# A change to a kernel

A Trainium2 kernel in raw Bass. Each change is traced through the code before it is run; then its result is given, and at the end why.

## The inputs

From the reference program:

~~~python
D_MODEL = 1024
BATCH = 1
SEQ = 512
DEPTH = 2
GRID_W = 64
CTX_LEN = 256
CHUNK = 64
GLA_HEADS = 4
GLA_DK = 64
GLA_DV = 128
GLA_GATE_RANK = 16
GLA_GATE_TAU = 16.0
ATT_Q_HEADS = 8
ATT_KV_HEADS = 2
ATT_HEAD_DIM = 64
ATT_GROUP = ATT_Q_HEADS // ATT_KV_HEADS
ROPE_AXIS_DIM = ATT_HEAD_DIM // 2
ROPE_THETA = 10000.0
Q_BLOCK = 128
HGRN_HEADS = 8
HGRN_DF = 128
HGRN_DV = D_MODEL // HGRN_HEADS
D_FF = ((8 * D_MODEL + 3 * 256 - 1) // (3 * 256)) * 256
EVEN_SIZES = (GLA_HEADS * GLA_DK, GLA_HEADS * GLA_DK, GLA_HEADS * GLA_DV, GLA_HEADS * GLA_DV, 2 * GLA_GATE_RANK,
              ATT_Q_HEADS * ATT_HEAD_DIM, ATT_KV_HEADS * ATT_HEAD_DIM, ATT_KV_HEADS * ATT_HEAD_DIM)
ODD_SIZES = (HGRN_HEADS * HGRN_DF,) * 3 + (HGRN_HEADS * HGRN_DV,) * 2
EVEN_MIX = GLA_HEADS * GLA_DV + ATT_Q_HEADS * ATT_HEAD_DIM
ODD_MIX = HGRN_HEADS * HGRN_DV
DEPTH_2 = 1
N_BRANCHES = 2
EPS = 1e-6
F32 = jnp.float32
DN_HEADS = 8
DN_DK = 128
DN_DV = 128
DN_CONV = 5
DN_CHUNK = 64
def setup_inputs(seed=0):
    out = dict(first_inputs(seed))
    for name, value in second_inputs(seed + 1).items():
        if name != "x":
            out[name + "_2"] = value
    return out
def setup_inputs(seed=0):
    import zlib
    import numpy as np
    out = dict(_drawn_inputs(seed))
    spreads = {}
    factors = {'norm_post_mix': 2.925,
     'norm_pre_ffn': 2.74,
     'norm_post_ffn': 3.254,
     'gla_b_gate': 5.496,
     'gla_out_norm': 4.129,
     'att_q_norm': 8.0,
     'att_k_norm': 8.0,
     'hgrn_lower_bounds': 8.0,
     'hgrn_out_norm': 4.314,
     'ctx_2': 3.491,
     'ada_b_2': 3.054,
     'norm1_g_2': 7.563,
     'norm2_g_2': 4.283,
     'dn_norm_g_2': 8.0,
     'q_a_norm_g_2': 8.0,
     'kv_a_norm_g_2': 8.0,
     'q_norm_g_2': 8.0,
     'k_norm_g_2': 8.0}
    for name, (base, spread) in spreads.items():
        noise = np.random.default_rng([zlib.crc32(name.encode()), seed]).standard_normal(out[name].shape)
        drawn = base * np.exp(spread * noise) if base else spread * noise
        out[name] = jnp.asarray(drawn.astype(out[name].dtype))
    for name, factor in factors.items():
        out[name] = (out[name] * factor).astype(out[name].dtype)
    return out
~~~

## The kernel

This version passes the check below. Parts that the changes do not touch are left out, as marked.

~~~python
import contextlib
import concourse.bass as bass
from concourse import mybir
F32 = mybir.dt.float32
U32 = mybir.dt.uint32
ALU = mybir.AluOpType
ACT = mybir.ActivationFunctionType
AX = mybir.AxisListType
P = 128
D = 1024
KD = D // P
CTX, LAT = 256, 512
N_TOK = CTX + LAT
TILES = N_TOK // P
CTX_TILES = CTX // P
# ... lines 16 to 53 left out
        self.sc, self.row, self.b0, self.b1 = sc, row, b0, b1
        self.w = w.rearrange("(p k) n -> p k n", p=P)
        self.bias = bias.rearrange("(a b g c) -> g a b c", a=1, b=12, g=MOD_GROUPS)
        self.mod = mod.rearrange("r (b g c) -> g r b c", b=12, g=MOD_GROUPS)
def columns(w, tiles, width=512, rows="(p k) n -> p k n", first=0, end=None):
# ... lines 59 to 61 left out
def linear(nc, tag, xT, kt, jobs, out, function, width=512, ring=3):
    jobs = list(jobs)
    tiles = max(len(job[3]) for job in jobs)
    units = [(j, i) for j, job in enumerate(jobs) for i in range(len(job[3]))]
    ends = [sum(len(job[3]) for job in jobs[:j + 1]) for j in range(len(jobs))]
    with (
        nc.sbuf_tensor(f"{tag}_w", [P, ring, kt, width], F32) as wt,
        nc.sbuf_tensor(f"{tag}_stage", [P, 2, tiles, width], F32) as stage,
        nc.psum_tensor(f"{tag}_ps", [P, 8, 512], F32) as ps,
        phase(nc, tag, f"w_in*{2 * ring}", "mm_done", "taken", "stored*2") as (block, S),
    ):
        halves = ((0, kt // 2), (kt // 2, kt))
        out_v = out.rearrange("(m p) n -> p m n", p=P)
        def store(sp, j):
            v, c, wd, its = jobs[j]
# ... lines 77 to 93 left out
        def _(pe):
            for u, (j, i) in enumerate(units):
                wd, t = jobs[j][2], jobs[j][3][i][0]
# ... lines 97 to 105 left out
        def _(act):
            for u, (j, i) in enumerate(units):
                c, wd = jobs[j][1:3]
# ... lines 109 to 124 left out
        ident = sb("ident", P)
# ... lines 126 to 131 left out
        ps = stack.enter_context(nc.psum_tensor(f"{tag}_ps", [P, 8, 512], F32))
        block, S = stack.enter_context(phase(nc, tag, "cond_in", "ident_in", f"x_in*{TILES}", f"w_in*{blocks}", "bias_in", "gain_in", "tables_in", "cond_exp", "cond_own", "cond_done",
                                             "squared", "mean_done", "root_done", "r_done", "xn_done", "turned_a", "turned_d", "taken_a", "taken_d",
                                             "mod_mm", "mod_out", "stored", "cols_in", "mul_done", "hT_a", "hT_d"))
# ... lines 136 to 236 left out
def closing(nc, tag, xT, kt, jobs, x, y, hT, ident, gate, norm, tile0=0, width=512, ring=3, before=None, token0=0, readout=None):
    mod_g, gate_at, gain = gate
    gain_n, mod_n, shift_at, scale_at = norm
    jobs = list(jobs)
    tiles = list(range(tile0, TILES))
# ... lines 242 to 248 left out
    with contextlib.ExitStack() as stack:
# ... lines 250 to 268 left out
        ps = stack.enter_context(nc.psum_tensor(f"{tag}_ps", [P, 8, 512], F32))
        block, S = stack.enter_context(phase(nc, tag, f"w_in*{2 * ring}", "gates_in", "cols_in", "before_in", "gate_done", "mul_done", "mm_done", "squared", "yg_done", "mean_done", "root_done",
                                             "r1_done", "x_done", "x_squared", "x_mean", "x_root", "r2_done", "xn_done", "turned_a", "turned_d", "taken_a", "taken_d", "head_done",
                                             "gain_o_in", "o_squared", "o_sum", "o_mean", "o_root", "o_r", "o_scaled", "o_silu", "o_gate", "o_done", "o_turned", "o_taken_a", "o_taken_d"))
# ... lines 273 to 278 left out
        order = extra + tiles
        nth = {t: n for n, t in enumerate(order)}
        @block.sync
        def _(sp):
            def weights(j):
                v, c, wd, _ = jobs[j]
# ... lines 285 to 306 left out
        def _(pe):
            def turn(t):
                n = nth[t]
                pe.wait_ge(S["xn_done"], n + 1)
                for half, (turned, taken) in enumerate(((S["turned_a"], S["taken_a"]), (S["turned_d"], S["taken_d"]))):
                    pe.wait_ge(taken, n)
                    for k in range(4):
                        mm = nc.tensor.transpose(ps[:, BANKS + half, k * P:(k + 1) * P], y[:, t, 4 * half + k::KD], ident)
                    mm.then_inc(turned, 1)
# ... lines 316 to 419 left out
        def _(dve):
# ... lines 421 to 425 left out
            def normed(t):
# ... lines 427 to 523 left out
def gate_up(nc, tag, hT, w_gate, w_up, hid, tok0, room, mod=None):
# ... lines 525 to 527 left out
    half = KD // 2
# ... lines 529 to 533 left out
    after, left = [], n_mod
# ... lines 535 to 543 left out
    with contextlib.ExitStack() as stack:
# ... lines 545 to 547 left out
        sums = room[:, 0:2 * 4 * half * P].rearrange("p (n s k f) -> p n s k f", n=2, s=4, k=half)
# ... lines 549 to 552 left out
        more = room[:, 2 * 4 * half * P:][:, 0:5 * span].rearrange("p (q n) -> p q n", q=5)
# ... lines 554 to 560 left out
        ps = stack.enter_context(nc.psum_tensor(f"{tag}_ps", [P, 8, 512], F32))
        block, S = stack.enter_context(phase(nc, tag, "w_in*4", "mod_in*2", "bias_in", "t1_done", "t2_done", "t3_done", "t4_done", "s1_done", "s3_done", "s2_done", "s4_done",
                                             "product", "p1_kept", "p2_taken", "p3_taken", "p4_taken", "p5_taken", "p6_taken", "p7_taken", "c22_made", "silu_done", "hid_made",
                                             "mod_mm", "mod_out", "mod_stored"))
        c11_made, c12_made, c21_made, c22_made = S["p2_taken"], S["p3_taken"], S["p4_taken"], S["c22_made"]
        taken = {1: S["p1_kept"], 2: S["p2_taken"], 3: S["p3_taken"], 4: S["p4_taken"], 5: S["p5_taken"], 6: S["p6_taken"], 7: S["p7_taken"]}
# ... lines 567 to 730 left out
        half = 1 << level
        same = a // (2 * half) == b // (2 * half)
# ... lines 733 to 737 left out
GLA_HEADS, GLA_DK, GLA_DV, GLA_RANK, GLA_TAU = 4, 64, 128, 16, 16.0
ATT_HEADS, ATT_KV, ATT_DH = 8, 2, 64
# ... lines 740 to 748 left out
def even_mixer(nc, tag, hT, w_in, w_gate, b_gate, o, og, second, raw, av, cst, ident):
    N, PAIRS, DK = N_TOK, GLA_HEADS // 2, GLA_DK
# ... lines 751 to 758 left out
    units, slots, dense = [], [], []
# ... lines 760 to 768 left out
        tiles = ((0, 1, 2), (3, 4))[n]
# ... lines 770 to 806 left out
        at, out = 0, {}
# ... lines 808 to 813 left out
    with contextlib.ExitStack() as stack:
# ... lines 815 to 824 left out
        bias = sb("bias", 2, PAIRS)
# ... lines 826 to 828 left out
        ps = stack.enter_context(nc.psum_tensor(f"{tag}_ps", [P, 8, 512], F32))
        block, S = stack.enter_context(phase(nc, tag, f"w_in*{ring}", "const_in", "cleared", "mm_done", "evac", "min_done", "log_done", "g_done",
                                             "a_ready", "k_ready", "k_mixed", "q_mixed", "k_scaled", "q_scaled", "t_done", "score", "placed",
                                             "turned", "kd_done", "ds_mm", "state_done", "out_mm", "o_done"))
# ... lines 833 to 865 left out
        def _(pe):
# ... lines 867 to 869 left out
            def quarter(u, q):
# ... lines 871 to 892 left out
                if what == "tokens":
                    wd = sum(c[1] for c in slots[j][3])
# ... lines 895 to 904 left out
                else:
                    pieces = (0, 1) if what == "qk" else [i - n for i in t]
# ... lines 907 to 939 left out
            def turn(p, b):
                if b == 0:
                    pe.wait_ge(S["k_scaled"], LEVELS * (p + 1))
                    pe.wait_ge(S["placed"], 32 * (p + 1))
                k2 = both(p % 2, SET_K, N)
                for n, (i, d) in enumerate(batch(b)):
                    c = turn_order[d][i]
                    mm = nc.tensor.transpose(ps[:, turn_bank[b], n * P:(n + 1) * P], k2[:, d, c * P:(c + 1) * P], ident)
                mm.then_inc(S["turned"], 1)
# ... lines 949 to 993 left out
        def _(act):
            def out(dst, src, scale=1.0):
                nc.scalar.activation(dst, src, ACT.Copy, scale=scale).then_inc(S["evac"], 1)
            def evacuate(u):
# ... lines 998 to 1000 left out
                lat, ctx = ps[:, bank, 0:LAT], ps[:, bank, 0:CTX]
# ... lines 1002 to 1085 left out
        def _(dve):
# ... lines 1087 to 1109 left out
            def scale(p, level):
# ... lines 1111 to 1169 left out
            for p in range(-1, PAIRS):
                for x, quarters in pace(p).items():
                    if p >= 0:
# ... lines 1173 to 1176 left out
                        elif x < 8:
                            scale(p, x - 1)
# ... lines 1179 to 1186 left out
            finish(PAIRS - 1)
def even_attention(nc, tag, raw, av, hT, scan, scan_gain, q_gain, k_gain, I, ident, mods, tokens):
    DH, N = ATT_DH, N_TOK
    oT = hT[:, 4:, :]
    SH = GLA_HEADS
    SW = SH * GLA_DV
    PAIRS, KEY = ATT_HEADS // 2, ATT_HEADS // 2
    scale = DH ** -0.5
    order = [2, 3, 4, 5, 0, 1]
# ... lines 1196 to 1201 stand in the diff
        for m in range(3 if t >= CTX_TILES else 1):
            jobs.append((u, m, "dve" if t >= CTX_TILES and m == 0 else "act"))
    jobs_through, dve_jobs, act_jobs = {}, {}, {}
    n_d = n_a = 0
    for n, (u, m, on) in enumerate(jobs):
        n_d += on == "dve"
        n_a += on == "act"
        jobs_through[u], dve_jobs[n], act_jobs[n] = n + 1, n_d, n_a
    jobs_of = {u: [n for n, job in enumerate(jobs) if job[0] == u] for u in range(len(units))}
    with contextlib.ExitStack() as stack:
# ... lines 1212 to 1216 left out
        swap = sb("swap", P)
        two = sb("two", 2)
# ... lines 1219 to 1221 left out
        rs = sb("rs", 5, TILES, 2)
        rk = sb("rk", P)
        tmp = sb("tmp", 2, LAT)
        st = sb("st", 2, 4, 2)
        probs = sb("probs", 2, 2, N)
# ... lines 1227 to 1229 left out
        sr = sb("scan_r", 3, TILES, SH)
        chunks = [(mod, b) for mod in mods for b in range(mod.b0, mod.b1)]
        n_mod = len(chunks)
        assert n_mod == OPENING + LOOP * PAIRS
        wm = sb("wm", 2, KD, 512)
        ot = sb("mod", n_mod, MOD_PART)
        ps = stack.enter_context(nc.psum_tensor(f"{tag}_ps", [P, 8, 512], F32))
        block, S = stack.enter_context(phase(nc, tag, "const_in", "squares", "ss_mm", "mean_done", "root_done", "rs_done", "rk_turned", "rk_copied", "rk_mm",
                                             "k_scaled", "gained", "swapped", "roped", "scores", "max_done", "exp_done", "normed", "b_normed", "turned",
                                             "dve_taken", "act_taken", "pv_done", "stored", "inverted", "rotated", "top_done",
                                             "scan_sq", "scan_sum", "scan_mean", "scan_root", "scan_r", "scan_silu", "scan_gate", "scan_scaled", "scan_done", "scan_turned", "scan_taken", "mod_in*2", "bias_in", "mod_mm", "mod_out", "mod_stored", "x_in"))
        CONSTS = 16 * (4 + 6)
        @block.sync
        def _(sp):
            for g, vec in enumerate((q_gain, k_gain)):
                for a in range(2):
                    sp.dma_start(gain[a * DH:(a + 1) * DH, g:g + 1], vec.rearrange("(p a) -> p a", a=1)).then_inc(S["const_in"], 16)
            for dst, src in ((cos, "rope_cos"), (sin, "rope_sin"), (swap, "rope_swap"), (two, "half_ones")):
                sp.dma_start(dst[:, :], I[src]).then_inc(S["const_in"], 16)
            sp.dma_start(sel[0:2 * TILES, :, :], I["pick_rows"]).then_inc(S["const_in"], 16)
            sp.dma_start(sn[:, :], over_partitions(scan_gain)).then_inc(S["const_in"], 16)
            at = 0
            for mod in mods:
                size = mod.b1 - mod.b0
                for g in range(MOD_GROUPS):
                    sp.dma_start(ot[MOD_ROWS[g], at:at + size, :], mod.bias[g][:, mod.b0:mod.b1, :].broadcast_to([2, size, MOD_PART])).then_inc(S["bias_in"], 16)
                at += size
            for m in range(n_mod):
                if m >= 2:
                    sp.wait_ge(S["mod_mm"], m - 1)
                mod, b = chunks[m]
                sp.dma_start(wm[:, m % 2, :, :], mod.w[:, :, b * 512:(b + 1) * 512]).then_inc(S["mod_in"][m % 2], 16)
                if m == 5:
                    for part, src in tokens:
                        sp.dma_start(part, src).then_inc(S["x_in"], 16)
            sp.wait_ge(S["mod_out"], n_mod)
            at = 0
            for mod in mods:
                size = mod.b1 - mod.b0
                for g in range(MOD_GROUPS):
                    sp.dma_start(mod.mod[g][:, mod.b0:mod.b1, :], ot[MOD_ROWS[g], at:at + size, :]).then_inc(S["mod_stored"], 16)
                at += size
            sp.wait_ge(S["mod_stored"], 16 * MOD_GROUPS * len(mods))
            sp.wait_ge(S["x_in"], 16 * len(tokens))
        tiles = [KEY, *range(PAIRS)]
        squares = probs[:, :, :, :].rearrange("p a b n -> p (a b n)").rearrange("p (t w) -> p t w", w=SW)
        def result(t):
# ... lines 1277 to 1288 stand in the diff
        def _(pe):
            def modulate(m, bank=7):
                mod = chunks[m][0]
                pe.wait_ge(S["mod_in"][m % 2], 16 * (m // 2 + 1))
                if bank == 7:
                    pe.wait_ge(S["mod_out"], m)
# ... lines 1295 to 1298 left out
                mm.then_inc(S["mod_mm"], 1)
# ... lines 1300 to 1306 left out
            pe.wait_ge(S["gained"], 1)
            nc.tensor.matmul(ps[:, 4, :], swap[:, :], raw[:, 0, CTX:], start=True, stop=True).then_inc(S["swapped"], 1)
# ... lines 1309 to 1311 left out
            nc.tensor.transpose(ps[0:2 * TILES, 5, 0:P], rs[:, KEY, :, :].rearrange("p c a -> p (c a)"), ident).then_inc(S["rk_turned"], 1)
            pe.wait_ge(S["rk_copied"], 1)
            for c in range(TILES):
                mm = nc.tensor.matmul(ps[:, 6 if c < CTX_TILES else 7, (c % 6 - (CTX_TILES if c >= CTX_TILES else 0)) * P:][:, 0:P], sel[0:2 * TILES, c, :], rk[0:2 * TILES, :], start=True, stop=True)
            mm.then_inc(S["rk_mm"], 1)
            modulate(2, 2)
            pe.wait_ge(S["k_scaled"], 2)
            nc.tensor.matmul(ps[:, 5, :], swap[:, :], raw[:, KEY, CTX:], start=True, stop=True).then_inc(S["swapped"], 1)
# ... lines 1320 to 1352 stand in the diff
                pe.wait_ge(S["act_taken"], act_jobs[n])
# ... lines 1354 to 1403 stand in the diff
            for n, i in enumerate(tiles):
                if n >= 2:
                    act.wait_ge(S["ss_mm"], n - 1)
                nc.scalar.activation(sq[:, n % 2, :], raw[:, i, :], ACT.Square).then_inc(S["squares"], 1)
            act.wait_ge(S["mean_done"], 1)
            nc.scalar.activation(ms[:, 1, :], ms[:, 0, :], ACT.Sqrt).then_inc(S["root_done"], 1)
            act.wait_ge(S["scan_mean"], 1)
            nc.scalar.activation(sr[:, 2, :, :], sr[:, 1, :, :], ACT.Sqrt).then_inc(S["scan_root"], 1)
            act.wait_ge(S["rk_turned"], 1)
            nc.scalar.copy(rk[0:2 * TILES, :], ps[0:2 * TILES, 5, 0:P]).then_inc(S["rk_copied"], 1)
            for t in range(TILES):
# ... lines 1415 to 1428 stand in the diff
                if u + 1 < len(units):
                    exponents(u + 1)
                if u and (u - 1) % TILES == TILES - 1:
                    store(j - 1, False)
                for n in jobs_of[u]:
                    m, on = jobs[n][1:]
                    if on == "act":
                        act.wait_ge(S["turned"], n + 1)
# ... lines 1437 to 1447 stand in the diff
        @block.gpsimd
        def _(pool):
            pool.wait_ge(S["const_in"], CONSTS)
            for t in range(TILES):
                pool.wait_ge(S["scan_silu"], t + 1)
                nc.gpsimd.tensor_tensor(out_gate(t), out_gate(t), sn[:, :].unsqueeze(1).broadcast_to([P, SH, GLA_DV]), ALU.mult).then_inc(S["scan_gate"], 1)
            for u, (j, t) in enumerate(units):
                pool.wait_ge(S["inverted"], u + 1)
                a = 0
                flat = probs[:, u % 2, a, 0:keys_of(t) * P]
                nc.gpsimd.tensor_scalar(flat, flat, st[:, u % 2, 3, a:a + 1], None, ALU.mult).then_inc(S["normed"], 1)
        @block.vector
        def _(dve):
            def modulated(m, bank):
                dve.wait_ge(S["mod_mm"], m + 1)
                if m == 0:
                    dve.wait_ge(S["bias_in"], 16 * MOD_GROUPS * len(mods))
                for g in range(MOD_GROUPS):
                    ins = nc.vector.tensor_tensor(ot[MOD_ROWS[g], m, :], ps[MOD_ROWS[g], bank, 0:MOD_PART], ot[MOD_ROWS[g], m, :], ALU.add)
                ins.then_inc(S["mod_out"], 1)
            def gained(j):
                nc.vector.tensor_scalar(raw[:, j, :], raw[:, j, :], gain[:, 0:1], None, ALU.mult).then_inc(S["gained"], 1)
            def rope(i, bank, n):
                dve.wait_ge(S["swapped"], n)
                if n > 1:
                    dve.wait_ge(S["roped"], n - 1)
                lat = raw[:, i, CTX:]
                nc.vector.tensor_tensor(tmp[:, 0, :], ps[:, bank, :], sin[:, :], ALU.mult).then_inc(S["rotated"], 1)
                nc.vector.tensor_tensor(tmp[:, 1, :], lat, cos[:, :], ALU.mult).then_inc(S["rotated"], 1)
                dve.wait_ge(S["rotated"], 2 * n)
                nc.vector.tensor_tensor(lat, tmp[:, 0, :], tmp[:, 1, :], ALU.add).then_inc(S["roped"], 1)
# ... lines 1479 to 1482 left out
                nc.vector.tensor_tensor(squares[:, t, :], scan[:, t, 0:SW], scan[:, t, 0:SW], ALU.mult).then_inc(S["scan_sq"], 1)
# ... lines 1484 to 1487 left out
                nc.vector.tensor_reduce(sr[:, 0, t, :], squares[:, t, :].rearrange("p (h f) -> p h f", h=SH), AX.X, ALU.add).then_inc(S["scan_sum"], 1)
            dve.wait_ge(S["scan_sum"], TILES)
            nc.vector.tensor_scalar(sr[:, 1, :, :], sr[:, 0, :, :], 1.0 / GLA_DV, EPS, ALU.mult, ALU.add).then_inc(S["scan_mean"], 1)
            dve.wait_ge(S["root_done"], 1)
            nc.vector.reciprocal(rs[:, :, :, :].rearrange("p i c a -> p (i c a)"), ms[:, 1, :]).then_inc(S["rs_done"], 1)
            dve.wait_ge(S["rk_mm"], 1)
            for half, (t0, t1) in enumerate(((0, CTX), (CTX, N))):
                nc.vector.scalar_tensor_tensor(raw[:, KEY, t0:t1], raw[:, KEY, t0:t1], gain[:, 1:2], ps[:, 6 + half, 0:t1 - t0] if half == 0 else ps[:, 7, 0:LAT],
                                               ALU.mult, ALU.mult).then_inc(S["k_scaled"], 1)
            dve.wait_ge(S["rs_done"], 1)
            nc.vector.tensor_scalar(rs[:, 0:PAIRS, :, :], rs[:, 0:PAIRS, :, :], scale, None, ALU.mult).then_inc(S["rs_done"], 1)
            dve.wait_ge(S["gained"], 1)
            rope(0, 4, 1)
            modulated(0, 0)
            modulated(1, 1)
            dve.wait_ge(S["k_scaled"], 2)
            rope(KEY, 5, 2)
            modulated(2, 2)
            modulated(3, 3)
            dve.wait_ge(S["rs_done"], 2)
            dve.wait_ge(S["scan_root"], 1)
            nc.vector.reciprocal(sr[:, 0, :, :], sr[:, 2, :, :]).then_inc(S["scan_r"], 1)
            dve.wait_ge(S["scan_r"], 1)
            def read_out(t):
                r = sr[:, 0, t, :].unsqueeze(2).broadcast_to([P, SH, GLA_DV])
                nc.vector.tensor_tensor(result(t), result(t), r, ALU.mult).then_inc(S["scan_scaled"], 1)
                dve.wait_ge(S["scan_scaled"], t + 1)
                dve.wait_ge(S["scan_gate"], t + 1)
                nc.vector.tensor_tensor(result(t), result(t), out_gate(t), ALU.mult).then_inc(S["scan_done"], 1)
# ... lines 1517 to 1550 stand in the diff
                        dve.wait_ge(S["turned"], n + 1)
# ... lines 1552 to 1558 stand in the diff
    F, B = 0, 1
    LATENT = TILES - CTX_TILES
    STEPS = 15
    turn_order = ((0, 1, 2, 3, 4), (1, 0, 5, 4, 3))
    batches = ((0, 2), (2, 4), (4, 5))
    levels = range(LEVELS)
# ... lines 1565 to 1570 left out
    units, slots, dense = [], [], []
# ... lines 1572 to 1607 left out
        at, out, total = 0, {}, sum(share)
# ... lines 1609 to 1614 left out
    with contextlib.ExitStack() as stack:
# ... lines 1616 to 1627 left out
        ps = stack.enter_context(nc.psum_tensor(f"{tag}_ps", [P, 8, 512], F32))
        block, S = stack.enter_context(phase(nc, tag, f"w_in*{ring}", "const_in", "top_done", "bounds_exp", "bounds_done", "mm_done", "evac", "q_done",
                                             "a_ready", "k_ready", "k_mixed", "q_mixed", "k_scaled", "q_scaled", "t_done", "score", "placed",
                                             "turned", "kd_done", "ds_mm", "state_done", "out_mm", "o_done", "own"))
        gate_out = sets[:, 0, 0:LATENT * D].rearrange("p (m d) -> p m d", m=LATENT)
        def diagonal(two, at, h, n, first=0):
# ... lines 1634 to 1669 left out
        def _(pe):
# ... lines 1671 to 1718 left out
            def turn(h, b):
                if b == 0:
                    pe.wait_ge(S["k_scaled"], LEVELS * (h + 1))
                if b == 2:
                    pe.wait_ge(S["placed"], 8 * h + 7)
                k2 = both(h % 2, SET_K, N)
                for n, (i, d) in enumerate(batch(b)):
                    c = turn_order[d][i]
                    mm = nc.tensor.transpose(ps[:, (6, 7, 4)[b], n * P:(n + 1) * P], k2[:, d, c * P:(c + 1) * P], ident)
                mm.then_inc(S["turned"], 1)
# ... lines 1729 to 1842 left out
        def _(dve):
# ... lines 1844 to 1849 left out
            dve.sem_inc(S["top_done"], 1)
# ... lines 1851 to 1867 left out
            def scale(h, level):
# ... lines 1869 to 1950 left out
def even_block(nc, I, hT, mix, x, cst, ident, mods, tokens):
    with (
        nc.sbuf_tensor("even_raw", [P, 5, N_TOK], F32) as raw,
        nc.sbuf_tensor("even_av", [P, TILES, ATT_KV * ATT_DH], F32) as av,
# ... lines 1955 to 1959 left out
def feed_forward(nc, tag, x, hT, y, ident, I, layer, mod, later, norm, tile0, before=None):
    with nc.sbuf_tensor(f"{tag}_hid", [P, DFF // P, N_TOK - tile0 * P], F32) as hid:
# ... lines 1962 to 1964 left out
def pair_rows(w):
    half = P // 2
    heads = w[GLA_HEADS * GLA_DV:, :].rearrange("(a j p) n -> a p j n", a=2, p=half)
    scan = w[0:GLA_HEADS * GLA_DV, :].rearrange("(k p) n -> p k n", p=P)
    return ((slice(0, P), scan),), ((slice(0, half), heads[0]), (slice(half, P), heads[1]))
def first_block(nc, I, x, hT, mix, cst, ident, sc, mod2):
# ... lines 1971 to 1983 left out
    with nc.sbuf_tensor("hgrn_sets", [P, 2, 3 * LAT + 4 * N_TOK], F32) as sets:
# ... lines 1985 to 1991 left out
def rope_tables():
    import numpy as np
    half = ATT_DH // 2
    inv = np.float32(10000.0) ** (-np.arange(0, half, 2, dtype=np.float32) / np.float32(half))
    row, col = np.divmod(np.arange(LAT), 64)
    ang = np.concatenate([row.astype(np.float32)[:, None] * inv, col.astype(np.float32)[:, None] * inv], -1)
    ang = np.tile(np.repeat(ang, 2, axis=1).T, (2, 1))
    swap = np.zeros((P, P), np.float32)
    even = np.arange(0, P, 2)
    swap[even + 1, even], swap[even, even + 1] = -1.0, 1.0
    two = np.zeros((P, 2), np.float32)
# ... lines 2003 to 2010 left out
MLA_HEADS, Q_RANK, KV_RANK, NOPE, ROPE, MLA_DV = 8, 384, 256, 128, 64, 128
MLA_DH = NOPE + ROPE
# ... lines 2013 to 2022 left out
def delta_mixer(nc, tag, hT, w_in, taps, a_log, dt_bias, o, o_out, spare, cst, ident):
    H, N = DN_HEADS, N_TOK
# ... lines 2025 to 2036 left out
        at = c * P + (GAP if c >= CTX_TILES else 0)
# ... lines 2038 to 2048 left out
    before, last_in = {}, {}
    for job in sides:
        before[job] = sorted({last_in[b] for b in side_banks[job[0]] if b in last_in}, key=side_n.get)
        last_in.update({b: job for b in side_banks[job[0]]})
    with contextlib.ExitStack() as stack:
# ... lines 2054 to 2075 left out
        qk = sb("qk", 2, 2, LATENT, P)
# ... lines 2077 to 2098 left out
        wd = room[:, 4 * P:8 * P].rearrange("p (a d v) -> p a d v", a=2, d=2)
        w = room[:, 8 * P:16 * P].rearrange("p (d c v) -> p d c v", d=2, c=LATENT)
        ps = stack.enter_context(nc.psum_tensor(f"{tag}_ps", [P, 8, 512], F32))
        block, S = stack.enter_context(phase(nc, tag, "const_in", "ab_in", "w_in*6", "ab_mm", "ab_out", "gates", "gates_act", "g_done", "sums_mm", "sums_exp", "neg_done",
                                             "side", "y_mm", "d_mm", "dt_mm", "ks_mm", "tr_mm", "su_mm", "o_mm",
                                             "padded", "raw", "tap0", "k_silu", "k_sq", "v_silu", "q_silu", "q_sq", "k_turned", "dec_out", "z_start", "y_out", "wd_out", "w_out", "to_out",
                                             "k_root", "q_root",
                                             "conv", "z_cp", "r_done", "w_cp", "w_start", "kk_out", "mt_done", "qk_out", "ssq_out", "ssk_out", "v_scaled", "b_done", "q_scaled", "rho", "s_done",
                                             "o_half", "o_done", "w_ident", "lt_done", "rhs_done", "b_wide", "qk_masked", "t_done", "stored"))
# ... lines 2108 to 2320 left out
        def _(act):
            def raw(what, h):
# ... lines 2323 to 2629 left out
def mla(nc, tag, hT, w_in, w_uq, w_ukv, q_a_gain, kv_a_gain, q_gain, k_gain, spare, v, cst_room, I, ident):
    H, N, PAIRS = MLA_HEADS, N_TOK, MLA_HEADS // 2
    LATENT = TILES - CTX_TILES
    scale = MLA_DH ** -0.5
# ... lines 2634 to 2636 left out
    with contextlib.ExitStack() as stack:
# ... lines 2638 to 2642 left out
        probs = sb("probs", 2, 2, N)
# ... lines 2644 to 2652 left out
        st = sb("st", 2, 4, 2)
# ... lines 2654 to 2662 left out
        swap, RT = cst_room[:, 0:P], cst_room[:, P:P + N]
        oT = hT
# ... lines 2665 to 2711 left out
        def scores_of(a):
            return ps[:, 2 * a:2 * a + 2, 0:N // 2]
# ... lines 2714 to 2720 left out
        def _(pe):
# ... lines 2722 to 2855 left out
            def qk(u):
                i, t = unit_list[u]
                if u:
                    pe.wait_ge(S["exp_done"], 2 * u)
                tok = slice((t - CTX_TILES) * P, (t - CTX_TILES + 1) * P)
                for a in (1, 0):
                    for half in range(2):
                        keys = slice(half * N // 2, (half + 1) * N // 2)
                        nc.tensor.matmul(ps[:, 2 * a + half, 0:N // 2], qn[:, 2 * i + a, tok], kn[:, 2 * i + a, keys], start=True, stop=False)
                for half in range(2):
                    keys = slice(half * N // 2, (half + 1) * N // 2)
                    for a in (1, 0):
                        rows = slice(a * ROPE, (a + 1) * ROPE)
                        mm = nc.tensor.matmul(ps[:, 2 * a + half, 0:N // 2], qp[rows, i, tok], kp[rows, i, keys], start=False, stop=True)
                        if half:
                            mm.then_inc(S["scores"], 1)
            def turn(u):
                for m in range(JOBS):
                    n = JOBS * u + m
                    if m == 0:
                        pe.wait_ge(S["b_normed"], u + 1)
                    if m == 1:
                        pe.wait_ge(S["normed"], u + 1)
                    if n >= 2:
                        pe.wait_ge(*taken_by(n - 2))
                    for q in range(4):
                        b, kt = divmod(4 * m + q, TILES)
                        mm = nc.tensor.transpose(ps[:, 4 + n % 2, q * P:(q + 1) * P], probs[:, u % 2, 1 - b, kt * P:(kt + 1) * P], ident)
                    mm.then_inc(S["turned"], 1)
            def values(i):
                n = JOBS * LATENT * (i + 1) - 1
                pe.wait_ge(*taken_by(n))
                pe.wait_ge(*taken_by(n - 2))
                for a in (1, 0):
                    if i:
                        pe.wait_ge(S["stored"], 2 * (i - 1) + (2 - a))
                    h = 2 * i + a
                    for kt in range(TILES):
                        mm = nc.tensor.matmul(ps[:, 6 + a, :], v[:, kt, h * P:(h + 1) * P], pT[:, (1 - a) * TILES + kt, :], start=kt == 0, stop=kt == TILES - 1)
                    mm.then_inc(S["pv_done"], 1)
# ... lines 2896 to 2989 left out
        def _(dve):
# ... lines 2991 to 3019 left out
            def rope(lat, bank, n):
                dve.wait_ge(S["swapped"], n)
                nc.vector.tensor_tensor(tmp[:, 0, :], ps[:, bank, :], sin[:, :], ALU.mult).then_inc(S["rotated"], 1)
                count[0] += 1
                own(nc.vector.tensor_tensor(tmp[:, 1, :], lat, cos[:, :], ALU.mult))
                nc.vector.tensor_tensor(lat, tmp[:, 0, :], tmp[:, 1, :], ALU.add).then_inc(S["q_roped"], 1)
                dve.wait_ge(S["q_roped"], n)
# ... lines 3027 to 3079 left out
            def highest(u):
                i, t = unit_list[u]
                c = t - CTX_TILES
                s = st[:, u % 2, :, :]
                if u >= 2:
                    dve.wait_ge(S["normed"], u - 1)
                for a in (1, 0):
                    dve.wait_ge(S["scores"], 2 * u + (2 - a))
                    nc.vector.tensor_reduce(s[:, 0, a:a + 1], scores_of(a), AX.XY, ALU.max).then_inc(S["top_done"], 1)
                    dve.wait_ge(S["top_done"], 2 * u + (2 - a))
                    r = sm[:, 5, c * H + 2 * i + a:c * H + 2 * i + a + 1]
                    nc.vector.scalar_tensor_tensor(s[:, 1, a:a + 1], s[:, 0, a:a + 1], -1.0, r, ALU.mult, ALU.mult).then_inc(S["max_done"], 1)
# ... lines 3092 to 3250 left out
def quarter_tables():
# ... lines 3252 to 3257 left out
    swap = np.zeros((P, P), np.float32)
# ... lines 3259 to 3265 left out
def route(nc, tag, hT, I, cst, ones, slot_iota, pick, pick_gateT, gated, load):
    tiles = TILES - CTX_TILES
    E = EXPERTS
    with contextlib.ExitStack() as stack:
# ... lines 3270 to 3276 left out
        taken = sb("taken", tiles, E)
# ... lines 3278 to 3363 left out
def experts(nc, tag, x, x_hat, pick, pick_gateT, gain, mod, w_gate, w_up, w_down, ident, ring, load, piece_in, pool, xs, hid, hidT, out):
# ... lines 3365 to 3368 left out
    pieces = 2 * (KD + len(rows))
# ... lines 3370 to 3389 left out
    with (
        nc.sbuf_tensor(f"{tag}_cols", [P, 3, KD], F32) as cols,
        nc.sbuf_tensor(f"{tag}_mul", [P, KD], F32) as mul,
        nc.sbuf_tensor(f"{tag}_gate", [P, D], F32) as gate,
# ... lines 3394 to 3626 left out
def program(nc, I, out):
    mod2 = nc.dram_tensor("mod2", (2, 6 * D), F32).ap()
    with (
        nc.sbuf_tensor("x_sb", [P, TILES, D], F32) as x,
        nc.sbuf_tensor("room", [P, 2 * TILES * D], F32) as room,
        nc.sbuf_tensor("conditions", [P, 4, KD], F32) as sc,
    ):
        hT = room[:, 0:TILES * D].rearrange("p (k t) -> p k t", k=KD)
        mix = room[:, TILES * D:].rearrange("p (m d) -> p m d", d=D)
        with nc.sbuf_tensor("cst", [P, N_TABLES, P], F32) as cst:
# ... lines 3637 to 3665 left out
~~~

## The check

Each version is built for the chip and then run in the instruction-level simulator with its race detector on. The run must end, and the outputs must be finite and agree with the reference within bounds. A version can fail by a data race, a semaphore race, a deadlock, NaN or inf, wrong values, a read of memory that it has not written, or a refusal by the build. The simulator fills memory that was never written with NaN and refuses most reads of bytes that still belong to an earlier tile. The race detector takes semaphore waits and drains, with what follows from them, as order. Queue order serves between TensorE's matmuls and transposes, except in the row-tile case below; on another engine it does not order a compute instruction's write after an earlier compute instruction's read, whatever the distance. It also counts as data races, when nothing orders them, two engines on one PSUM bank and 32-partition quadrant, reads included; two matmuls from different row tiles of one tiling mode into one bank and quadrant; and two Pool instructions in which different Q7 cores both read or both write the same 16 partitions, the cores being counted from each operand's start partition. A wait on an engine's compute instruction covers its earlier compute instructions. Most reads of SBUF or PSUM bytes last written under another tensor's name are refused, padding included.

## Change 1, to the kernel above

~~~diff
--- before.py
+++ after.py
@@ -1196,6 +1196,7 @@
     units = [(j, t) for j in range(PAIRS) for t in order]
     LAT_UNITS = TILES - CTX_TILES
     OPENING, LOOP = 4, 4
+    TURN, OTHER = 6, 7
     MOD_AT = (0, 1, 3, 4)
     jobs = []
     for u, (j, t) in enumerate(units):
@@ -1277,12 +1278,10 @@
             return scan[:, t, 0:SW].rearrange("p (h f) -> p h f", h=SH)
         def out_gate(t):
             return scan[:, t, SW:].rearrange("p (h f) -> p h f", h=SH)
-        def scores_of(a, t):
-            return ps[:, 2 * a:2 * a + 2, 0:N // 2] if t >= CTX_TILES else ps[:, 2 * a, 0:CTX]
+        def scores_of(u, a, k0, k1):
+            return ps[:, 3 * (u % 2):3 * (u % 2) + 3, :].rearrange("p b n -> p (b n)")[:, a * N + k0:a * N + k1]
         def probs_of(u, a, t):
-            if t >= CTX_TILES:
-                return probs[:, u % 2, a, :].rearrange("p (b k) -> p b k", b=2)
-            return probs[:, u % 2, a, 0:CTX]
+            return probs[:, u % 2, a, 0:keys_of(t) * P]
         def keys_of(t):
             return TILES if t >= CTX_TILES else CTX_TILES
         @block.tensor
@@ -1320,33 +1319,31 @@
             modulate(3, 3)
             def qk(u):
                 j, t = units[u]
-                if u:
-                    pe.wait_ge(S["exp_done"], 2 * u)
+                if u >= 2:
+                    pe.wait_ge(S["exp_done"], 2 * (u - 1))
                 if t == order[0]:
                     pe.wait_ge(S["roped"], 2 if j == 0 else j + 2)
-                for half in range(2 if t >= CTX_TILES else 1):
-                    wd = N // 2 if t >= CTX_TILES else CTX
-                    for a in range(2):
-                        rows = slice(a * DH, (a + 1) * DH)
-                        mm = nc.tensor.matmul(ps[:, 2 * a + half, 0:wd], raw[rows, j, t * P:(t + 1) * P], raw[rows, KEY, half * wd:(half + 1) * wd], start=True, stop=True)
-                        if half == (1 if t >= CTX_TILES else 0):
-                            mm.then_inc(S["scores"], 1)
-            def turn(u):
+                pieces = ((0, 0, LAT), (1, CTX, N), (0, LAT, N), (1, 0, CTX)) if t >= CTX_TILES else ((0, 0, CTX), (1, 0, CTX))
+                for n, (a, k0, k1) in enumerate(pieces):
+                    rows = slice(a * DH, (a + 1) * DH)
+                    mm = nc.tensor.matmul(scores_of(u, a, k0, k1), raw[rows, j, t * P:(t + 1) * P], raw[rows, KEY, k0:k1], start=True, stop=True)
+                    if n >= len(pieces) - 2:
+                        mm.then_inc(S["scores"], 1)
+            def turn(u, n):
                 j, t = units[u]
                 n_keys = keys_of(t)
-                for n in jobs_of[u]:
-                    m = jobs[n][1]
-                    if m == 0:
-                        pe.wait_ge(S["b_normed"], u + 1)
-                    if m == 1 or t < CTX_TILES:
-                        pe.wait_ge(S["normed"], u + 1)
-                    if n >= 2:
-                        on = jobs[n - 2][2]
-                        pe.wait_ge(S[f"{on}_taken"], (dve_jobs if on == "dve" else act_jobs)[n - 2])
-                    for i in range(4):
-                        b, kt = divmod(4 * m + i, n_keys)
-                        mm = nc.tensor.transpose(ps[:, 4 + n % 2, i * P:(i + 1) * P], probs[:, u % 2, 1 - b, kt * P:(kt + 1) * P], ident)
-                    mm.then_inc(S["turned"], 1)
+                m = jobs[n][1]
+                if m == 0:
+                    pe.wait_ge(S["b_normed"], u + 1)
+                if m == 1 or t < CTX_TILES:
+                    pe.wait_ge(S["normed"], u + 1)
+                if n:
+                    on = jobs[n - 1][2]
+                    pe.wait_ge(S[f"{on}_taken"], (dve_jobs if on == "dve" else act_jobs)[n - 1])
+                for i in range(4):
+                    b, kt = divmod(4 * m + i, n_keys)
+                    mm = nc.tensor.transpose(ps[:, TURN, i * P:(i + 1) * P], probs[:, u % 2, 1 - b, kt * P:(kt + 1) * P], ident)
+                mm.then_inc(S["turned"], 1)
             def taken(u):
                 n = jobs_of[u][-1]
                 pe.wait_ge(S["dve_taken"], dve_jobs[n])
@@ -1354,50 +1351,50 @@
             def values(j, lat):
                 if j:
                     pe.wait_ge(S["stored"], 2 * j)
+                pe.wait_ge(S["mod_out"], OPENING + LOOP * j + (3 if lat else 4))
                 n_keys = TILES if lat else CTX_TILES
                 for kt in range(n_keys):
                     for a in range(2):
                         rows = slice(a * DH, (a + 1) * DH)
                         src = (pT if lat else pTc)[:, (1 - a) * n_keys + kt, :]
-                        mm = nc.tensor.matmul(ps[rows, 6 if lat else 7, 0:LAT if lat else CTX], av[:, kt, rows], src, start=kt == 0, stop=kt == n_keys - 1)
+                        mm = nc.tensor.matmul(ps[rows, OTHER, 0:LAT if lat else CTX], av[:, kt, rows], src, start=kt == 0, stop=kt == n_keys - 1)
                 mm.then_inc(S["pv_done"], 1)
             def turn_scan(t):
                 pe.wait_ge(S["scan_done"], t + 1)
-                if t % 2 == 0 and t:
-                    pe.wait_ge(S["stored"], t - 1)
-                pe.wait_ge(S["scan_taken"], t)
                 for k in range(SH):
-                    mm = nc.tensor.transpose(ps[:, 6, k * P:(k + 1) * P], scan[:, t, k * P:(k + 1) * P], ident)
+                    mm = nc.tensor.transpose(ps[:, TURN, k * P:(k + 1) * P], scan[:, t, k * P:(k + 1) * P], ident)
                 mm.then_inc(S["scan_turned"], 1)
             pe.wait_ge(S["roped"], 2)
             pe.wait_ge(S["mod_out"], OPENING)
             qk(0)
+            qk(1)
             for u, (j, t) in enumerate(units):
                 at = u % TILES
-                if u + 1 < len(units):
-                    qk(u + 1)
+                if at in (2, 4) and j < TILES // 2:
+                    pe.wait_ge(S["scan_taken"], 2 * j + at // 2)
+                for n in jobs_of[u]:
+                    turn(u, n)
+                    if n == jobs_of[u][0] and u + 2 < len(units):
+                        qk(u + 2)
                 if at == 2 and j + 1 < PAIRS:
                     pe.wait_ge(S["gained"], j + 2)
                     pe.wait_ge(S["mod_out"], OPENING + LOOP * j + 2)
-                    nc.tensor.matmul(ps[:, 7, :], swap[:, :], raw[:, j + 1, CTX:], start=True, stop=True).then_inc(S["swapped"], 1)
-                turn(u)
+                    nc.tensor.matmul(ps[:, OTHER, :], swap[:, :], raw[:, j + 1, CTX:], start=True, stop=True).then_inc(S["swapped"], 1)
                 if at in (1, 3) and j < TILES // 2:
+                    taken(u)
                     turn_scan(2 * j + at // 2)
                 if at == 0 and j:
                     pe.wait_ge(S["stored"], 2 * j)
                 if at == 3 and j + 1 < PAIRS:
                     pe.wait_ge(S["roped"], j + 3)
+                if at == LAT_UNITS:
+                    taken(u - 1)
+                    values(j, True)
+                    pe.wait_ge(S["stored"], 2 * j + 1)
                 if at in MOD_AT:
                     modulate(OPENING + LOOP * j + MOD_AT.index(at))
-                if at == LAT_UNITS:
-                    taken(u - 1)
-                    pe.wait_ge(S["scan_taken"], min(2 * j + 2, TILES))
-                    values(j, True)
                 if at == TILES - 1:
-                    if j + 1 < PAIRS:
-                        pe.wait_ge(S["roped"], j + 3)
                     taken(u)
-                    pe.wait_ge(S["mod_out"], OPENING + LOOP * (j + 1))
                     values(j, False)
         @block.scalar
         def _(act):
@@ -1415,14 +1412,14 @@
                 nc.scalar.activation(out_gate(t), out_gate(t), ACT.Silu).then_inc(S["scan_silu"], 1)
             def store(j, lat):
                 act.wait_ge(S["pv_done"], 2 * j + (1 if lat else 2))
-                nc.scalar.copy(oT[:, j, CTX:] if lat else oT[:, j, 0:CTX], ps[:, 6, :] if lat else ps[:, 7, 0:CTX]).then_inc(S["stored"], 1)
+                nc.scalar.copy(oT[:, j, CTX:] if lat else oT[:, j, 0:CTX], ps[:, OTHER, :] if lat else ps[:, OTHER, 0:CTX]).then_inc(S["stored"], 1)
             def exponents(u):
                 j, t = units[u]
                 for a in (1, 0):
-                    act.wait_ge(S["max_done"], 2 * u + (2 - a))
+                    act.wait_ge(S["max_done"], 2 * u + 2)
                     if u >= 2:
                         act.wait_ge(S["turned"], jobs_through[u - 2])
-                    nc.scalar.activation(probs_of(u, a, t), scores_of(a, t), ACT.Exp, bias=st[:, u % 2, 1, a:a + 1], scale=rs[:, j, t, a:a + 1],
+                    nc.scalar.activation(probs_of(u, a, t), scores_of(u, a, 0, keys_of(t) * P), ACT.Exp, bias=st[:, u % 2, 1, a:a + 1], scale=rs[:, j, t, a:a + 1],
                                          accum_out=st[:, u % 2, 2, a:a + 1]).then_inc(S["exp_done"], 1)
             exponents(0)
             for u, (j, t) in enumerate(units):
@@ -1437,11 +1434,11 @@
                         if j:
                             act.wait_ge(S["pv_done"], 2 * j - (1 if t >= CTX_TILES else 0))
                         dst = pT[:, 4 * m:4 * m + 4, (t - CTX_TILES) * P:(t - CTX_TILES + 1) * P] if t >= CTX_TILES else pTc[:, :, t * P:(t + 1) * P]
-                        nc.scalar.copy(dst, ps[:, 4 + n % 2, :].rearrange("p (i q) -> p i q", i=4)).then_inc(S["act_taken"], 1)
+                        nc.scalar.copy(dst, ps[:, TURN, :].rearrange("p (i q) -> p i q", i=4)).then_inc(S["act_taken"], 1)
                 if u % TILES in (1, 3) and j < TILES // 2:
                     r = 2 * j + u % TILES // 2
                     act.wait_ge(S["scan_turned"], r + 1)
-                    nc.scalar.copy(hT[:, 0:SH, r * P:(r + 1) * P], ps[:, 6, :].rearrange("p (k q) -> p k q", k=SH)).then_inc(S["scan_taken"], 1)
+                    nc.scalar.copy(hT[:, 0:SH, r * P:(r + 1) * P], ps[:, TURN, :].rearrange("p (k q) -> p k q", k=SH)).then_inc(S["scan_taken"], 1)
                 if u % TILES == LAT_UNITS:
                     store(j, True)
             store(PAIRS - 1, False)
@@ -1517,34 +1514,30 @@
             def highest(u):
                 j, t = units[u]
                 s = st[:, u % 2, :, :]
-                if u >= 2:
-                    dve.wait_ge(S["normed"], u - 1)
                 for a in (1, 0):
-                    dve.wait_ge(S["scores"], 2 * u + a + 1)
-                    nc.vector.tensor_reduce(s[:, 0, a:a + 1], scores_of(a, t), AX.XY if t >= CTX_TILES else AX.X, ALU.max).then_inc(S["top_done"], 1)
+                    dve.wait_ge(S["scores"], 2 * u + 2)
+                    nc.vector.tensor_reduce(s[:, 0, a:a + 1], scores_of(u, a, 0, keys_of(t) * P), AX.X, ALU.max).then_inc(S["top_done"], 1)
                     dve.wait_ge(S["top_done"], 2 * u + (2 - a))
                     nc.vector.scalar_tensor_tensor(s[:, 1, a:a + 1], s[:, 0, a:a + 1], -1.0, rs[:, j, t, a:a + 1], ALU.mult, ALU.mult).then_inc(S["max_done"], 1)
             highest(0)
             for u, (j, t) in enumerate(units):
                 s = st[:, u % 2, :, :]
                 at = u % TILES
+                if u + 1 < len(units):
+                    highest(u + 1)
                 dve.wait_ge(S["exp_done"], 2 * u + 2)
+                if u >= 2:
+                    dve.wait_ge(S["normed"], u - 1)
                 nc.vector.reciprocal(s[:, 3, :], s[:, 2, :]).then_inc(S["inverted"], 1)
                 dve.wait_ge(S["inverted"], u + 1)
                 flat = probs[:, u % 2, 1, 0:keys_of(t) * P]
                 nc.vector.tensor_scalar(flat, flat, s[:, 3, 1:2], None, ALU.mult).then_inc(S["b_normed"], 1)
-                if u + 1 < len(units):
-                    highest(u + 1)
                 if u < TILES:
                     read_out(u)
                 if at - 1 in MOD_AT:
-                    modulated(OPENING + LOOP * j + MOD_AT.index(at - 1), 7)
-                if j + 1 < PAIRS:
-                    if at == 1:
-                        gained(j + 1)
-                    if at == 2:
-                        dve.wait_ge(S["gained"], j + 2)
-                        rope(j + 1, 7, j + 3)
+                    modulated(OPENING + LOOP * j + MOD_AT.index(at - 1), OTHER)
+                if j + 1 < PAIRS and at == 1:
+                    gained(j + 1)
                 for n in jobs_of[u]:
                     m, on = jobs[n][1:]
                     if on == "dve":
@@ -1552,7 +1545,10 @@
                         if j:
                             dve.wait_ge(S["pv_done"], 2 * j - 1)
                         nc.vector.tensor_copy(pT[:, 4 * m:4 * m + 4, (t - CTX_TILES) * P:(t - CTX_TILES + 1) * P],
-                                              ps[:, 4 + n % 2, :].rearrange("p (i q) -> p i q", i=4)).then_inc(S["dve_taken"], 1)
+                                              ps[:, TURN, :].rearrange("p (i q) -> p i q", i=4)).then_inc(S["dve_taken"], 1)
+                if j + 1 < PAIRS and at == 2:
+                    dve.wait_ge(S["gained"], j + 2)
+                    rope(j + 1, OTHER, j + 3)
 HGRN_HEADS = 8
 def odd_mixer(nc, tag, hT, w_in, bounds, o, sets, spare, cst, ident):
     H, N = HGRN_HEADS, N_TOK
~~~

### Trace

1. Hunks in order.
- Constants: TURN bank 6 and OTHER bank 7.
- `scores_of`: three-bank view, banks 0-2 for even u and 3-5 for odd u, a at column a*N. `probs_of` becomes flat.
- PE `qk`: four matmul pieces, waits on "exp_done" two units back. `turn` goes job by job through bank 6.
- PE `values`, `turn_scan`: banks 7 and 6, a new "mod_out" wait in `values`, new "scan_taken" and "stored" waits in the main loop. The main loop runs `qk` two units ahead.
- ACT: `store` from bank 7, `exponents` waits for both maxima, copies come from bank 6.
- DVE: `highest` waits for both scores, and is called before the reciprocal. The "normed" wait, the rope and the bank numbers move.

2. Geometry of `scores_of`. N = 768, so two heads fill 1536 columns, exactly 3 banks of 512. For a latent unit the pieces `((0, 0, LAT), (1, CTX, N), (0, LAT, N), (1, 0, CTX))` give:
- a=0, keys 0..512: columns 0..512, bank 0.
- a=1, keys 256..768: columns 1024..1536, bank 2.
- a=0, keys 512..768: columns 512..768, bank 1, first half.
- a=1, keys 0..256: columns 768..1024, bank 1, second half.

No piece crosses a bank and all 1536 columns are written, so operand size and coverage close.

3. Are two groups sharing bank 1 safe as to bits? Each piece is one matmul with `start=True, stop=True`. The second clears the bits of the bank, not the data, and nothing accumulates afterwards. The values close.

4. Are the two bank 1 writes safe as accesses? The operands are `raw[rows, j, t * P:(t + 1) * P]` and `raw[rows, KEY, k0:k1]` with `rows = slice(a * DH, (a + 1) * DH)`, DH = 64. For a=0 the contraction lies on partitions 0-63, for a=1 on 64-127. The Trainium skill's TensorE page takes the row tile position from the operands' start partition, so these are row tiles 0 and 64 of one tiling mode. Both have 128 output columns, so both write all four quadrants. Piece 3 (row tile 0) and piece 4 (row tile 64) are adjacent in the queue and both write bank 1 (bank 4 for odd u).
The loop body holds no wait: after the opening waits of `qk` there is only the matmul and, for n >= 2, `mm.then_inc(S["scores"], 1)`. No PE wait on "scores" stands between them. Queue order does not serve across row tiles of one tiling mode, and the Trainium skill's PSUM page says that two TensorE writes from different row tiles of one tiling mode into one bank × quadrant raise a collision, disjoint columns being no excuse. Here each write is 256 columns wide.
The removed code wrote `ps[:, 2 * a + half, 0:wd]`, giving a=0 banks 0 and 1 and a=1 banks 2 and 3, never a shared bank. So this is a new conflict, met in `qk(0)`: units[0] is (0, 2), a latent tile.

5. Context units: (0, 0, CTX) gives columns 0..256 in bank 0, (1, 0, CTX) gives 768..1024 in bank 1. No sharing inside the unit. Only latent units conflict, and the first unit is one.

6. Could a deadlock come earlier? Start: `pe.wait_ge(S["roped"], 2)` and "mod_out" 4 are served by DVE's rope(0), rope(KEY) and modulated(0..3), all ahead of `highest(0)`. `qk(0)` has no exp wait. It is reached.

7. First trips afterwards. qk(1) uses banks 3-5 with no exp wait. Turn(0, 0) needs b_normed 1. DVE at u=0 does highest(1) first, needing scores 4, which qk(1) supplied. Then exp_done 2: ACT's exponents(0) needs max_done 2. After that turn, qk(2) waits exp_done 2, which covers both reads of banks 0-2. DVE's maxima precede through max_done. This closes.
Turn(0, 1) needs normed 1 from the pool and dve_taken 1, whose DVE copy waits only turned 1. This closes.

8. Middle trip, u=4 (j=0, at=4). `scan_taken` 2 comes from ACT at u=3. Values waits mod_out 7, and DVE's modulated(6) runs at at=4 before its job copy. `stored` 1 comes from ACT's store at the end of u=4, after exponents(5), which needs max_done 12 from highest(5) in DVE's u=4; qk(5) was issued in PE's u=3. Then modulate(7) writes bank 7 after the store has read it. At u=5 values waits mod_out 8, from DVE's modulated(7). No cycle.
At u=6 ACT does exponents(7), then store(0, False) with pv_done 2 already given; PE waits stored 2 before modulate(8). This closes.

9. Rope on bank 7. At at=2 PE waits mod_out 4+4j+2, met by DVE's modulated at at=2 before its jobs, then issues the swap. DVE ropes at the end of at=2. PE's modulate at at=3 waits roped j+3. qk(6), issued at u=4, wants roped 3, given at u=2. Ordered.

10. Bank 6 handoffs: `if n:` waits for the taking of job n-1. turn_scan follows `taken(u)`, and the next turn at at 2 or 4 waits scan_taken 2j+1 or 2j+2. This closes; for j=3 no scan turn exists.

11. `st` reuse: highest(u+1) writes fields 0 and 1 of slot (u+1)%2. The exps of u-1 that read field 1 were waited for by DVE at u-1. The pool reads field 3, rewritten only after `dve.wait_ge(S["normed"], u - 1)`. This closes. Last trip u=23: qk is guarded by `u + 2 < len(units)` and highest by u+1.

12. Weighing. The synchronisation of the new schedule holds wherever printed. The fault is step 4: two row tiles write one PSUM bank in all quadrants with nothing between them, on every schedule, from the first `qk`. It precedes any later effect on values. The forecast is a data race reported as a PSUM bank conflict between the third and fourth score matmuls.

Verdict before the run: it fails with a data race (chance of passing: 4 in 100).

### Result

The version failed with a data race.

~~~text
PsumBankConflict: PSUM bank conflict (core 0): PE WRITE(att0_ps) and the earlier PE WRITE(att0_ps) both use PSUM bank 1, partitions 0-31, and nothing orders them: the earlier instruction is PE instruction #974 and engine PE is only synchronized with PE instructions through #971. PSUM collision: two Tensor Engine matmuls from different row tiles (stationary operands at SBUF partitions 0 and 64, tiling mode 64x128) write the same PSUM bank quadrant (partitions 0-127 and 0-127) without ordering. The PE array runs different row tiles of one tiling mode concurrently; on trn2 this is NRT error 1004 (PSUM_COLLISION) at 4 or more fp32 columns per matmul and silently wrong sums at 1-2 columns.
Prior Instruction I-2265 :  PE Matmult out=[dt.float32@att0_ps_set+512:[[4096, 128], [1, 256]]] in=[dt.float32@even_raw_set+3584:[[3840, 64], [1, 256]], dt.float32@even_raw_set+256:[[3840, 64], [1, 128]]] start_tensor_calc=True stop_tensor_calc=True tile_size=(64, 128) tile_position=(0, 0)  update:S[att0_scores0]++1
Current Instruction I-2266 :  PE Matmult out=[dt.float32@att0_ps_set+768:[[4096, 128], [1, 256]]] in=[dt.float32@even_raw_set+248832:[[3840, 64], [1, 256]], dt.float32@even_raw_set+246016:[[3840, 64], [1, 128]]] start_tensor_calc=True stop_tensor_calc=True tile_size=(64, 128) tile_position=(64, 0)  update:S[att0_scores0]++1
~~~

## Trying a fix

Step 4 found this fault: piece `(0, LAT, N)` is the prior I-2265, tile_position (0, 0), offset 512; `(1, 0, CTX)` is I-2266, tile_position (64, 0), offset 768. Both use bank 1. In this layout two 768-column heads share three banks, so a completion wait or an explicit drain is required between them.

~~~diff
--- before.py
+++ after.py
@@ -1327,4 +1327,6 @@
                 for n, (a, k0, k1) in enumerate(pieces):
                     rows = slice(a * DH, (a + 1) * DH)
+                    if n == 3:
+                        pe.wait_ge(S["scores"], 2 * u + 1)
                     mm = nc.tensor.matmul(scores_of(u, a, k0, k1), raw[rows, j, t * P:(t + 1) * P], raw[rows, KEY, k0:k1], start=True, stop=True)
                     if n >= len(pieces) - 2:
~~~

Each earlier unit adds two to "scores" and the third piece adds one more, so `2 * u + 1` waits for exactly that piece; only PE's own earlier work supplies it, so no cycle arises. Context units have two pieces and never share a bank. The same banks return two units later behind "exp_done". The remaining risk is a second fault in the longer schedule, hidden because the first run stopped in `qk(0)`; the printed handoffs on banks 6 and 7 close. Chance of passing: 87 in 100.

The patched version passed the check.

The pass confirms the wait as a cure in the simulator, and that no second fault stops the longer schedule there; the patched version was not run on a chip. The wait is on the completion of the matmul that first writes the shared bank. It gives up the overlap of the last two score pieces in latent units. `values` also pairs two heads, but both contract over all 128 partitions of `av`, so nothing there needs mending.

## Why change 1 failed

The check and the Trainium skill's PSUM page give the deciding rule: PE queue order does not order two matmuls of different row tiles of one tiling mode that write one bank and quadrant. Before the change `ps[:, 2 * a + half, 0:wd]` kept the two heads in separate bank pairs. On a chip the fault is real: the page measured the collision error at widths far below these 256-column writes.

The trace in hindsight. Steps 2 and 4 decided it, and both hold: step 2 places the pieces in the banks, step 4 adds the row tiles and the missing wait. One detail of step 8 is false: DVE has no job copy at `at` = 4, because that unit is a context tile and its single job is on "act". modulated(6) still runs there, so the closure stands. Step 6 leans on left-out lines for PE's first modulate calls. The failing run stops in `qk(0)` and says nothing on steps 7 to 11; the patched version keeps that schedule and passes the simulator, which supports their closures there.

To carry over. When a change moves the outputs of matmuls that contract over 64 partitions or fewer within PSUM, list bank and row tile for each one. Where two row tiles of one tiling mode share a bank and quadrant, look for a completion wait or a drain between them, or an order that follows from one, since PE queue order does not serve and disjoint columns do not help.
